# A change to a kernel

A Trainium2 kernel in raw Bass. Each change is traced through the code before it is run; then its result is given, and at the end why.

## The inputs

From the reference program:

~~~python
D_MODEL = 1024
BATCH = 1
SEQ = 256
DEPTH = 2
HEAD_DIM = 64
ATTN_SCALE = HEAD_DIM ** -0.5
SWA_HEADS = D_MODEL // 128
SWA_KV_HEADS = SWA_HEADS // 4
SWA_GROUP = SWA_HEADS // SWA_KV_HEADS
SWA_WINDOW = 128
SWA_BLOCK = 128
SC_WIDTH = D_MODEL // 2
SC_KSIZE = 3
MOBA_HEADS = D_MODEL // 128
MOBA_BLOCK = 256
MOBA_TOPK = 3
MOBA_QCHUNK = 32
N_ALIBI_HEADS = SWA_HEADS + MOBA_HEADS
FFN_HIDDEN = -(-8 * D_MODEL // (3 * 256)) * 256
ALPHA = (2 * DEPTH) ** 0.25
BETA = (8 * DEPTH) ** -0.25
LN_EPS = 1e-5
A_Q = SWA_HEADS * HEAD_DIM
A_KV = SWA_KV_HEADS * HEAD_DIM
C_QKV = MOBA_HEADS * HEAD_DIM
PROJ_SIZES = (A_Q, A_KV, A_KV,
              SC_WIDTH, SC_WIDTH, SC_WIDTH,
              C_QKV, C_QKV, C_QKV,
              D_MODEL, D_MODEL, D_MODEL)
PROJ_SPLITS = tuple(int(s) for s in np.cumsum(PROJ_SIZES)[:-1])
PROJ_WIDTH = int(sum(PROJ_SIZES))
GRID_W = 64
CTX_LEN = 256
N_MIXERS = 2
N_A_LAYERS = (DEPTH + 1) // 2
N_B_LAYERS = DEPTH // 2
CHUNK = 64
def setup_inputs(seed=0):
    out = dict(first_inputs(seed))
    for name, value in second_inputs(seed + 1).items():
        if name != "x":
            out[name + "_2"] = value
    return out
def setup_inputs(seed=0):
    import zlib
    import numpy as np
    out = dict(_drawn_inputs(seed))
    spreads = {}
    factors = {'attn_sinks': 8.0,
     'norm_mix_g_2': 5.526,
     'norm_ffn_g_2': 5.124,
     'final_norm_g_2': 2.714,
     'mlstm_conv_b_2': 8.0,
     'mlstm_igate_b_2': 8.0,
     'mlstm_head_norm_g_2': 8.0,
     'ret_group_norm_g_2': 8.0}
    for name, (base, spread) in spreads.items():
        noise = np.random.default_rng([zlib.crc32(name.encode()), seed]).standard_normal(out[name].shape)
        drawn = base * np.exp(spread * noise) if base else spread * noise
        out[name] = jnp.asarray(drawn.astype(out[name].dtype))
    for name, factor in factors.items():
        out[name] = (out[name] * factor).astype(out[name].dtype)
    return out
~~~

## The kernel

This version passes the check below. Parts that the changes do not touch are left out, as marked.

~~~python
import concourse.bass as bass
from concourse import mybir
from contextlib import ExitStack
F32 = mybir.dt.float32
U32 = mybir.dt.uint32
ALU = mybir.AluOpType
ACT = mybir.ActivationFunctionType
X_AXIS = mybir.AxisListType.X
P = 128
D = 1024
KT = D // P
SEQ = 256
TT = SEQ // P
DEPTH = 2
ALPHA = (2 * DEPTH) ** 0.25
# ... lines 16 to 21 left out
HALF = 512
HIDDEN = 2816
FFN_TILES = HIDDEN // P
RING = 6
PANEL = 4096
# ... lines 27 to 35 left out
class BankPlan:
    REL, EV, TICK, HOLD = "rel", "ev", "tick", "hold"
# ... lines 38 to 76 left out
    def full(self, stage, key, i=0):
        _, v, per, _, _ = self.units[stage, key]
        return i * per + v
    def free(self, stage, key, i=0):
        _, _, _, u, per = self.units[stage, key]
        return i * per + (u + 1)
    def emptied(self, stage, key, i=0):
# ... lines 84 to 87 left out
        self.eng, self.sem, self.n = eng, sem, 0
# ... lines 89 to 92 left out
def view(ap, *dims):
    names = "abcd"[:len(dims)]
    return ap.rearrange(f"p ({' '.join(names)}) -> p {' '.join(names)}", **dict(zip(names[1:], dims[1:])))
# ... lines 96 to 100 left out
SEVEN = (1, 6, 5, 2, 3, 7, 4)
# ... lines 102 to 105 left out
    banks = (("A", (5, 6)), ("B", (3, 7)), ("C", (1, 2)), ("D", (4,)))
# ... lines 107 to 128 left out
def out_steps(tiles):
    R, last, steps = BankPlan.REL, tiles[-1], []
# ... lines 131 to 141 left out
    banks = (("A", (5, 6)), ("B", (3, 7)), ("C", (1, 2)), ("D", (4,)))
    return [banks[n] for n in (2, 0, 1, 3)] if i == 0 else banks
def plan_second(banks):
    R = BankPlan.REL
# ... lines 146 to 154 left out
        for key in BESIDE0.get(h, ()):
# ... lines 156 to 172 left out
        for key in BESIDE1.get(h, ()):
# ... lines 174 to 191 left out
def plan_moe(banks, layer):
    R, EV = BankPlan.REL, BankPlan.EV
# ... lines 194 to 198 left out
    for kind, e in expert_steps():
        if kind in "guy" and besides(layer, kind, e):
            order += [BankPlan.TICK, (kind, e)]
        elif kind in "guy":
# ... lines 203 to 212 left out
def second_block(nc, ctx, banks, I, K, out, S):
    def sb(name, shape, dt=F32):
        return ctx.enter_context(nc.sbuf_tensor(name, shape, dt))
    def sem(name):
        return ctx.enter_context(nc.semaphore(name))
    ring, arena, ht, x, c, lnp, const, st = (S[n] for n in ("ring", "arena", "ht", "x", "c", "lnp", "const", "st"))
# ... lines 219 to 221 left out
    psum, pe_done, panel_in = S["psum"], S["pe_done"], S["panel_in"]
# ... lines 223 to 323 left out
    def sync(sp, load_panel):
# ... lines 325 to 331 left out
        def experts(layer):
# ... lines 333 to 339 left out
            for kind, e in rest[:3] + [("u", 1)] + rest[3:]:
# ... lines 341 to 353 left out
                for h in range(2):
# ... lines 355 to 357 left out
                    sp.dma_start(view(ring[:, slot, :], PANEL // D, D), rows[:, 4 * h:4 * h + 4, :]
                                 ).then_inc(panel_in[slot], 32)
# ... lines 360 to 375 left out
    def gpsimd(pool):
# ... lines 377 to 391 left out
        for h in range(HEADS):
            if h == 1:
                pool.wait_ge(pe_done, banks.full("mix0", ("aT",)))
# ... lines 395 to 397 left out
        pool.wait_ge(pe_done, banks.full("mix0", ("o", 1, 3)))
# ... lines 399 to 404 left out
        pool.wait_ge(pe_done, banks.full("mix1", ("hT", LAT, 3)))
        pool.dma_start(arena[:, 12288:14848], K["ret"]).then_inc(Q["ret_loaded"], 16)
        pool.dma_start(arena[:, 14848:15360], K["rope"]).then_inc(Q["ret_loaded"], 16)
        pool.wait_ge(pe_done, banks.full("mix1", ("g", 1, 3)))
        pool.dma_start(gb[:, LAT, :], mods_rows[1, 0:1, 0:D].to_broadcast([P, D])).then_inc(gb_in, 16)
        pool.wait_ge(pe_done, banks.full("exp1", ("g", 1)))
        pool.dma_start(c[:, 0, :], I["final_norm_g_2"].rearrange("(a d) -> a d", a=1).to_broadcast([P, D])
                       ).then_inc(Q["gain_loaded"], 16)
    def tensor(pe):
        mm, panel, state, transposes = nc.tensor.matmul, S["panel"], S["state"], S["transposes"]
        open_bank, wait_emptied = S["open_bank"], S["wait_emptied"]
# ... lines 416 to 424 left out
        def factors(c, k, slot, made_left, made_right):
            row = view(slot[:, 4 * (c in (2, 4)) + k, :], 2, 2, P)[:, :, 1 if c in (4, 7) else 0, :]
            left = made_left[c][:, k] if c in made_left else row
            a = SEQ * (c == 3)
            right = made_right[c][:, k, :] if c in made_right else hT[:, 4 * (c in (2, 3)) + k, a:a + SEQ]
            return left, right
        def project(stage, keys, slot, lhs):
            for t, key in keys:
                bank = open_bank(pe, stage, key)
                for k in range(KT):
                    last = mm(bank, lhs[:, k, P * t:P * t + P], slot[:, k, :], start=k == 0, stop=k == KT - 1)
                last.then_inc(pe_done, 1)
# ... lines 437 to 445 left out
        for i in range(4):
# ... lines 447 to 449 left out
            for name, two in unit_banks(i):
                bank = open_bank(pe, "mix0", ("qk", i, name))
                for j, c in enumerate(two):
# ... lines 453 to 456 left out
                    for k in range(4):
                        left, right = factors(c, k, slot, qk_left, qk_right)
# ... lines 459 to 462 left out
        bank = open_bank(pe, "mix0", ("gr",))
# ... lines 464 to 467 left out
        bank = open_bank(pe, "mix0", ("rb",))
# ... lines 469 to 476 left out
        def key_value(i):
# ... lines 478 to 480 left out
            for name, two in unit_banks(i):
                bank = open_bank(pe, "mix1", ("kv", i, name))
                for j, c in enumerate(two):
# ... lines 484 to 488 left out
                    for k in range(4):
                        left, right = factors(c, k, state["kv"], kv_left, kv_right)
# ... lines 491 to 507 left out
        bank = open_bank(pe, "mix0", ("rbb",))
# ... lines 509 to 511 left out
        bank = open_bank(pe, "mix0", ("aT",))
# ... lines 513 to 770 left out
    def scalar(act):
        step, full_bank, wait_emptied = S["astep"], S["full_bank"], S["wait_emptied"]
# ... lines 773 to 802 left out
        def take(stage, key, dst, func=ACT.Copy, part=None, scale=1.0, i=0):
            bank, freed = full_bank(act, stage, key, i)
            bank = bank if part is None else bank[:, 0:part]
            if len(dst.shape) == 3:
                bank = view(bank, dst.shape[1], dst.shape[2])
            A(dst, bank, func, scale=scale).then_inc(freed, 1)
# ... lines 809 to 823 left out
        act.wait_ge(S["x_ready"], TT * DEPTH + 1)
# ... lines 825 to 847 left out
        for kind, n, t in BEFORE0:
            gate_out(n, t)
        bank, freed = full_bank(act, "mix0", ("aT",))
# ... lines 851 to 854 left out
        for h in range(HEADS + 1):
            if h < HEADS:
                w = wbuf[h % 2]
                act.wait_ge(rows_in[h % 2], 16 * (h // 2 + 1))
                if h >= 2:
                    act.wait_ge(pe_done, banks.full("mix0", ("h", h - 2, 3)))
# ... lines 861 to 958 left out
        step(A(logg_t, logg_t, ACT.Exp, scale=-1.0))
# ... lines 960 to 964 left out
        act.wait_ge(pe_done, banks.full("mix1", ("kv", 5, "D")))
        def ret_gate(n, t):
            take("mix1", ("g", n, t), rg[:, t - 2, HALF * n:HALF * n + HALF], ACT.Silu)
        for h in range(HEADS + 1):
            if h < HEADS:
                if h >= 2:
                    act.wait_ge(pe_done, banks.full("mix1", ("o", h - 2)))
# ... lines 972 to 1003 left out
    def vector(dve):
        V = nc.vector
        step, full_bank, wait_emptied = S["vstep"], S["full_bank"], S["wait_emptied"]
        TS, STT, TTo = V.tensor_scalar, V.scalar_tensor_tensor, V.tensor_tensor
# ... lines 1008 to 1038 left out
        def diagonals(stage, layer, part, src):
            buf = gate_diag_of(stage)
            for m, (s, n) in enumerate((s, n) for s in src for n in range(2)):
                if m >= buf.shape[1]:
                    dve.wait_ge(pe_done, banks.full(stage, ("gbc", src[(m - 2) // 2], m % 2)))
# ... lines 1044 to 1046 left out
        def tiles_out(layer, src, tiles, gates):
# ... lines 1048 to 1050 left out
            for t in tiles:
# ... lines 1052 to 1055 left out
                for n in range(2):
# ... lines 1057 to 1059 left out
                    wait_emptied(dve, stage, ("wo", n, t))
# ... lines 1061 to 1094 left out
        def query_key_panel(n):
            n_panel = banks.stage_panels["mix0"][0] + n
            dve.wait_ge(panel_in[n_panel % RING], 32 * (n_panel // RING + 1))
            w = view(ring[:, n_panel % RING, :], KT, 2, 2, P)
            return [w[:, 4 * c:4 * c + 4, :, r, :] for c in range(2) for r in range(2)]
        b11, b12, b21, b22 = (hT[:, 4 * r:4 * r + 4, SEQ * c:SEQ * c + SEQ] for r in range(2) for c in range(2))
        a11, a21, a12, a22 = query_key_panel(0)
        TTo(qk_right[5], b12, b11, ALU.subtract).then_inc(Q["h0_sums_ready"], 1)
        TTo(qk_left[5], a21, a22, ALU.add).then_inc(Q["qk_sums_ready"], 1)
        dve.wait_ge(Q["h0_sums_ready"], 1)
        TTo(qk_right[6], b22, qk_right[5], ALU.subtract).then_inc(Q["h0_sums_ready"], 1)
        dve.wait_ge(Q["qk_sums_ready"], 1)
        TTo(qk_left[6], qk_left[5], a11, ALU.subtract).then_inc(Q["qk_sums_ready"], 1)
        dve.wait_ge(Q["qk_sums_ready"], 2)
        TTo(qk_left[3], a12, qk_left[6], ALU.subtract).then_inc(Q["qk_sums_ready"], 1)
        TTo(qk_right[7], b22, b12, ALU.subtract).then_inc(Q["h0_sums_ready"], 1)
        TTo(a21, a11, a21, ALU.subtract).then_inc(Q["qk_sums_ready"], 1)
        dve.wait_ge(Q["h0_sums_ready"], 2)
        TTo(qk_right[4], qk_right[6], b21, ALU.subtract).then_inc(Q["h0_sums_ready"], 1)
# ... lines 1114 to 1132 left out
        def second_sums():
            dve.wait_ge(pe_done, banks.full("mix0", ("qk", 1, "A")) + 1)
            a11, a21, a12, a22 = query_key_panel(1)
            TTo(qk_left[5], a21, a22, ALU.add).then_inc(Q["qk_sums_ready"], 1)
            dve.wait_ge(Q["qk_sums_ready"], 5)
            TTo(qk_left[6], qk_left[5], a11, ALU.subtract).then_inc(Q["qk_sums_ready"], 1)
            dve.wait_ge(Q["qk_sums_ready"], 6)
            TTo(qk_left[3], a12, qk_left[6], ALU.subtract).then_inc(Q["qk_sums_ready"], 1)
            TTo(a21, a11, a21, ALU.subtract).then_inc(Q["qk_sums_ready"], 1)
        def query_key_parts(i):
# ... lines 1143 to 1157 left out
            TTo(to[1][0], sum_167, part[4], ALU.subtract).then_inc(freed["D"], 1)
# ... lines 1159 to 1183 left out
        bank, freed = full_bank(dve, "mix0", ("gr",))
        TS(gate_rows, bank, gate_bias, None, ALU.add).then_inc(freed, 1)
        wait_emptied(dve, "mix0", ("gr",))
        bank, freed = full_bank(dve, "mix0", ("rb",))
# ... lines 1188 to 1191 left out
        STT(out=t_rows[64:128, :], in0=gate_rows[64:128, :], scalar=-1.0, in1=gate_rows[64:128, :], op0=ALU.mult,
            op1=ALU.max).then_inc(Q["abs_ready"], 1)
        step(V.memset(one_rows, 1.0))
        dve.wait_ge(Q["softplus_ready"], 1)
        step(STT(out=lf_rows[0:64, :], in0=gate_rows[64:128, :], scalar=0.0, in1=t_rows[64:128, :], op0=ALU.min,
                 op1=ALU.subtract))
# ... lines 1198 to 1206 left out
        step(STT(out=b_rows[0:64, :], in0=b_rows[0:64, :], scalar=-1.0, in1=lf_rows[0:64, :], op0=ALU.mult,
                 op1=ALU.subtract))
# ... lines 1209 to 1211 left out
        bank, freed = full_bank(dve, "mix0", ("rbb",))
# ... lines 1213 to 1304 left out
        def moe(layer):
# ... lines 1306 to 1320 left out
            TTo(lv, lv, spread(mx, EXPERTS), ALU.subtract).then_inc(Q["shift_ready"], 1)
# ... lines 1322 to 1443 left out
        def key_value_sums(n):
            n_panel = banks.stage_panels["mix1"][0] + 2 + n
            dve.wait_ge(panel_in[n_panel % RING], 32 * (n_panel // RING + 1))
            if n:
                dve.wait_ge(pe_done, banks.full("mix1", ("kv", 2 * n - 1, "A")) + 1)
            w = view(ring[:, n_panel % RING, :], KT, 2, 2, P)
            a11, a21, a12, a22 = (w[:, 4 * c:4 * c + 4, :, r, :] for c in range(2) for r in range(2))
            s1, s2, s4 = (kv_left[m] for m in (5, 6, 3))
            TTo(s1, a21, a22, ALU.add).then_inc(Q["kv_sums_ready"], 1)
            dve.wait_ge(Q["kv_sums_ready"], 4 * n + 1)
            TTo(s2, s1, a11, ALU.subtract).then_inc(Q["kv_sums_ready"], 1)
            dve.wait_ge(Q["kv_sums_ready"], 4 * n + 2)
            TTo(s4, a12, s2, ALU.subtract).then_inc(Q["kv_sums_ready"], 1)
            TTo(a21, a11, a21, ALU.subtract).then_inc(Q["kv_sums_ready"], 1)
        def key_value_parts(i):
# ... lines 1459 to 1472 left out
            TTo(kv_tile(i, 1, 0), sum_167, part[4], ALU.subtract).then_inc(freed["D"], 1)
# ... lines 1474 to 1478 left out
        b11, b12, b21, b22 = (hT[:, 4 * r:4 * r + 4, SEQ * c:SEQ * c + SEQ] for r in range(2) for c in range(2))
        for n, (out, in0, in1) in enumerate(((kv_right[5], b12, b11), (kv_right[6], b22, kv_right[5]),
                                             (kv_right[7], b22, b12), (kv_right[4], kv_right[6], b21))):
            TTo(out, in0, in1, ALU.subtract).then_inc(Q["hT_sums_ready"], 1)
# ... lines 1483 to 1485 left out
        STT(out=logg_t, in0=logg, scalar=-1.0, in1=logg, op0=ALU.mult, op1=ALU.max).then_inc(Q["logg_abs_ready"], 1)
# ... lines 1487 to 1504 left out
        STT(out=logg, in0=logg, scalar=0.0, in1=logg_t, op0=ALU.min, op1=ALU.subtract).then_inc(Q["logg_ready"], 1)
# ... lines 1506 to 1572 left out
        bank, freed = full_bank(dve, "mix1", ("yT", 3))
# ... lines 1574 to 1579 left out
        for t in range(TT):
            STT(out=x[:, t, :], in0=x[:, t, :], scalar=rs[:, 2 + t:3 + t], in1=c[:, 0, :], op0=ALU.mult,
                op1=ALU.mult).then_inc(Q["final_ready"], 1)
    return {"sync": sync, "gpsimd": gpsimd, "tensor": tensor, "scalar": scalar, "vector": vector}
def program(nc, I, K, out):
    banks = BankPlan()
    R, EV = BankPlan.REL, BankPlan.EV
# ... lines 1587 to 1590 left out
    def sevens(q, count=1):
        steps = []
        for n in range(q, q + count):
            for name, _ in product_banks(n):
                steps += [("sv", n, name)] + [BankPlan.TICK] * (name == "A")
            steps += [R]
        return steps
    def branch(kind):
        return [(f"m{kind}", m) for m in range(4)] + [R]
    layer = [(BankPlan.HOLD, BANKS - 1, ("adaG",))] + [("xT", t, m) for t in range(TT) for m in range(2)]
    layer += sevens(FIRST["b"]) + [("par",)] + sevens(FIRST["b"] + 1, 2)
    layer += [("aq", 0), ("aq", 1), R, ("ak",), ("av",), R, EV] + [("sa", h) for h in range(HEADS)]
    layer += sevens(FIRST["cq"]) + sevens(FIRST["ck"]) + [EV] + [("cv", 0), ("cv", 1), R] + [("sc", h) for h in range(HEADS)]
# ... lines 1604 to 1610 stand in the diff
        layer += {0: [("adaT", 0)], 1: [("adaT", 1)], 2: [("adaT", 2)], 6: [("adaG",), R], 8: [("adaGT",)]}.get(p, [])
    layer += [EV] * 4 + [("dn", c) for c in SEVEN] + [R]
# ... lines 1613 to 1619 stand in the diff
        plan_second(banks)
    w_in, w_out = I["w_in"], I["w_out"]
    ctx = ExitStack()
    with ctx:
        def sb(name, shape, dt=F32):
            return ctx.enter_context(nc.sbuf_tensor(name, shape, dt))
        def sem(name):
            return ctx.enter_context(nc.semaphore(name))
        ring = sb("ring", [P, RING, PANEL])
        arena = sb("arena", [P, 16384])
        ht = sb("ht", [P, 4096])
# ... lines 1631 to 1646 left out
        psum = ctx.enter_context(nc.psum_tensor("psum", [P, BANKS, HALF], F32))
# ... lines 1648 to 1653 left out
        gate_a = view(ht[:, 2048:4096], 8, SEQ)
# ... lines 1655 to 1661 left out
        ada_acc, ada_g = view(spare[:, :], 2, 2, HALF), arena[:, 8448:8704]
# ... lines 1663 to 1665 left out
        S_PLACES = [
            [ht[:, 2048:3072], ht[:, 3072:4096], c[:, 0, :]],
            [arena[:, 3072:4096], arena[:, 4096:5120], arena[:, 5120:6144]],
            [ht[:, 2048:3072], ht[:, 3072:4096], arena[:, 6912:7936]],
# ... lines 1670 to 1687 left out
        def tiles_of(q):
            if q < 3:
                four = bpart[:, q]
            elif q < 5:
                four = (cq, ck)[q - 3]
            elif q < FIRST["ff"]:
# ... lines 1694 to 1698 left out
                    ((0, 6656), (1, 6784), (2, 9472), (3, 6912), (10, 6656), (11, 6784))}
        hid_sums = view(arena[:, 9984:14208], 3, PAIRS, P)
        w_sums = [[view(spare[:, 0:1024], 2, HALF), view(spare[:, 1024:2048], 2, HALF), view(arena[:, 14208:15232], 2, HALF)],
# ... lines 1702 to 1708 stand in the diff
        par_rows, par2_rows = par_both[:, 0:128], par_both[:, 128:256]
        rmax, nmax, sums, recip, sink_e = (st[:, 16 * n:16 * n + 16] for n in range(5))
        nsink = st[:, 80:96]
# ... lines 1712 to 1716 left out
        panel_in = [sem(f"panel_in_{s}") for s in range(RING)]
        pe_done = sem("pe_done")
        bank_free = [sem(f"bank_free_{b}") for b in range(BANKS)]
        dve_step, act_step = sem("dve_step"), sem("act_step")
        x_loaded, const_loaded, par_loaded = sem("x_loaded"), sem("const_loaded"), sem("par_loaded")
        dist_loaded, par_rest_loaded = sem("dist_loaded"), sem("par_rest_loaded")
        const_rest_loaded = sem("const_rest_loaded")
        sinks_loaded, ln1_loaded, ln2_loaded = sem("sinks_loaded"), sem("ln1_loaded"), sem("ln2_loaded")
        x_ready, x1_ready, cT_ready = sem("x_ready"), sem("x1_ready"), sem("cT_ready")
        sinks_used, c_cols_ready = sem("sinks_used"), sem("c_cols_ready")
        yb_ready, merged_ready = sem("yb_ready"), sem("merged_ready")
        nmax_ready = {k: sem(f"nmax_{k}_ready") for k in "ac"}
        exp_ready = {k: sem(f"exp_{k}_ready") for k in "ac"}
        probs_ready = {k: sem(f"probs_{k}_ready") for k in "ac"}
        var_ready, std_ready = sem("var_ready"), sem("std_ready")
        out_stored, sil_ready = sem("out_stored"), sem("sil_ready")
# ... lines 1733 to 1738 stand in the diff
        ada_bias_loaded, ada_b_ready = sem("ada_bias_loaded"), sem("ada_b_ready")
        mods_saved, mods_ffn_loaded, ffn_par_loaded = sem("mods_saved"), sem("mods_ffn_loaded"), sem("ffn_par_loaded")
        S = dict(locals())
# ... lines 1742 to 1753 left out
        def open_bank(pe, stage, key, i=0):
            b = banks.bank(stage, key)
            pe.wait_ge(bank_free[b], banks.free(stage, key, i))
            return psum[:, b, :]
        def full_bank(eng, stage, key, i=0):
            eng.wait_ge(pe_done, banks.full(stage, key, i))
            b = banks.bank(stage, key)
            return psum[:, b, :], bank_free[b]
        def wait_emptied(eng, stage, key, i=0):
            eng.wait_ge(bank_free[banks.bank(stage, key)], banks.emptied(stage, key, i))
        S.update(open_bank=open_bank, full_bank=full_bank, wait_emptied=wait_emptied)
# ... lines 1765 to 1819 left out
        def _(sp):
            def load_panel(n, width, parts):
                if n >= RING:
                    first, _, _ = banks.release[n - RING]
                    sp.wait_ge(pe_done, first)
                slot = view(ring[:, n % RING, :], PANEL // width, width)
                for where, src in parts:
                    where = where if isinstance(where, tuple) else (slice(0, P), where)
                    sp.dma_start(slot[where], src).then_inc(panel_in[n % RING], 32 // len(parts))
# ... lines 1829 to 1836 left out
            else:
                sp.wait_ge(x_ready, 6)
# ... lines 1839 to 1841 left out
        def _(pool):
            for dst, at, src in par_parts[4:]:
                pool.dma_start(dst[at:at + src.shape[0], :], src).then_inc(par_rest_loaded, 16)
            for l in range(DEPTH):
                if l:
                    pool.wait_ge(sinks_used, l)
                pool.dma_start(sinks, I["attn_sinks"][l:l + 1, :].to_broadcast([P, HEADS])).then_inc(sinks_loaded, 16)
                if l == 0:
# ... lines 1850 to 1855 stand in the diff
                pool.dma_start(gain_ffn[:, l, :], I["norm_ffn_g_2"][l].rearrange("(p j) -> p j", p=P)).then_inc(ffn_par_loaded, 16)
                pool.wait_ge(probs_ready["c"], l + 1)
                for q in range(4):
# ... lines 1859 to 1871 left out
                pool.wait_ge(x1_ready, 2 * l + 2)
                for m, w in enumerate(("ln2_g", "ln2_b")):
                    pool.dma_start(lnp[:, m, :], I[w][l:l + 1, :].to_broadcast([P, D])).then_inc(ln2_loaded, 16)
                pool.wait_ge(pe_done, banks.full("layer", ("sv", SEVENS - 1, "D"), l))
# ... lines 1876 to 1879 left out
        def _(pe):
            mm = nc.tensor.matmul
            state = {"panel": banks.stage_panels["layer"][0]}
            def panel(i, width):
                n = state["panel"]
                state["panel"] += 1
                per = state.get("per", 0)
                pe.wait_ge(panel_in[n % RING], i * (32 * per // RING) + 32 * (n // RING + 1))
                return view(ring[:, n % RING, :], PANEL // width, width)
# ... lines 1889 to 1896 left out
            for l in range(DEPTH):
# ... lines 1898 to 1926 left out
                def factor_pair(q, c, k, u, slot):
                    w = slot[:, 4 * (c in (2, 4)) + k, SEQ * u:SEQ * u + SEQ]
                    left_made, right_made = left_sums(q), right_sums(q)
                    left = left_made[c][:, k, u, :] if c in left_made else w[:, P:SEQ] if c in (4, 7) else w[:, 0:P]
# ... lines 1931 to 1933 left out
                def seven_products(q):
                    slot = panel(l, HALF)
                    for name, two in product_banks(q):
                        bank = open_bank(pe, "layer", ("sv", q, name), l)
                        for j, c in enumerate(two):
# ... lines 1939 to 1944 left out
                            for u in range(2):
                                for k in range(4):
                                    left, right = factor_pair(q, c, k, u, slot)
# ... lines 1948 to 1995 left out
                def project(keys, slot, lhs, k_tiles=KT):
                    for t, key in enumerate(keys):
                        bank = open_bank(pe, "layer", key, l)
                        for k in range(k_tiles):
                            last = mm(bank, lhs[:, k, P * t:P * t + P], slot[:, k, :], start=k == 0, stop=k == k_tiles - 1)
                        last.then_inc(pe_done, 1)
# ... lines 2002 to 2031 left out
                project_T(("mb",), panel(l, D), yb, tiles=4, k_tiles=4)
# ... lines 2033 to 2036 left out
                project_T(("ma",), panel(l, D), ya, tiles=4, k_tiles=4)
# ... lines 2038 to 2041 left out
                wait_emptied(pe, "layer", ("cv", 1), l)
                attend_values("c", lambda r, g: 2 * r + g, zc, cv, lambda h: 64 * h)
                wait_emptied(pe, "layer", ("pvc", 3), l)
# ... lines 2045 to 2052 stand in the diff
                    bank = open_bank(pe, "layer", ("ada", p), l)
                    for k in range(KT):
                        for j in range(4):
# ... lines 2056 to 2061 left out
                transpose_x("x1T", x1_ready, 0)
                ada(0)
                ada(1)
                transpose_x("x1T", x1_ready, 1)
                ada(2)
                turned_x("x1T")
                for p in range(PAIRS):
# ... lines 2069 to 2073 left out
                    if p == 8:
                        wait_emptied(pe, "layer", ("adaG",), l)
                        transposes("layer", ("adaGT",), [ada_g[:, P * j:P * j + P] for j in range(2)], l)
                def factors(c, i, slot, sums):
                    a11, a12, a22 = hid[:, 2 * i, 0:P], hid[:, 2 * i + 1, 0:P], hid[:, 2 * i + 1, P:SEQ]
# ... lines 2079 to 2081 left out
                    b11, t1 = slot[:, 2 * r, 0:HALF], slot[:, 2 * r, HALF:D]
                    b21, b22 = slot[:, 2 * r + 1, 0:HALF], slot[:, 2 * r + 1, HALF:D]
                    t3, t2, t4 = (e[:, r, :] for e in sums)
                    return {1: (a11, b11), 2: (a12, b21), 3: (s4, b22), 4: (a22, t4), 5: (s1, t1), 6: (s2, t2),
                            7: (s3, t3)}[c]
                slots = [panel(l, D)]
                pe.wait_ge(hid_sums_ready, l * 2 + 1)
                down = {}
                for d in range(4):
# ... lines 2091 to 2093 left out
                    for c in SEVEN:
                        if d == 0:
                            down[c] = open_bank(pe, "layer", ("dn", c), l)
                        for i in (2 * d, 2 * d + 1):
                            left, right = factors(c, i, slots[d], w_sums[d % 3])
# ... lines 2099 to 2103 left out
                for c in SEVEN:
                    for i in range(8, PAIRS):
                        left, right = factors(c, i, slots[i // 2], w_sums[i // 2 % 3])
# ... lines 2107 to 2117 left out
        def _(act):
# ... lines 2119 to 2124 left out
            for l in range(DEPTH):
                def take(key, dst, func=ACT.Copy, part=None):
                    bank, freed = full_bank(act, "layer", key, l)
                    bank = bank if part is None else bank[:, 0:part]
                    if len(dst.shape) == 3:
                        bank = view(bank, dst.shape[1], dst.shape[2])
                    A(dst, bank, func).then_inc(freed, 1)
# ... lines 2132 to 2165 left out
                for m in range(2):
                    take(("aq", m), aq[:, 2 * m:2 * m + 2, :])
                take(("ak",), ak, part=SEQ)
                take(("av",), av, part=SEQ)
# ... lines 2170 to 2175 left out
                for t in range(TT):
                    take(("cv", t), cv[:, t, :])
# ... lines 2178 to 2191 left out
                sigmoid(10)
                def root(n, t):
                    act.wait_ge(var_ready, 4 * l + 2 * n + t + 1)
# ... lines 2195 to 2200 stand in the diff
                ada_out(0)
                ada_out(1)
# ... lines 2203 to 2217 stand in the diff
                    ada_out(p)
                root(1, 1)
                act.wait_ge(mods_saved, l * 64 + 64)
# ... lines 2221 to 2223 left out
        def _(dve):
# ... lines 2225 to 2227 left out
            TS, STT, TTo = V.tensor_scalar, V.scalar_tensor_tensor, V.tensor_tensor
# ... lines 2229 to 2235 left out
            for m in range(TT):
                V.memset(st[:, 240 + m:241 + m], 0.0).then_inc(x_ready, 1)
            dve.wait_ge(const_loaded, 16)
            for l in range(DEPTH):
                def weight_sums(q):
                    n_panel = SEVEN_PANELS[q]
                    dve.wait_ge(panel_in[n_panel % RING], l * (32 * LAYER_PANELS // RING) + 32 * (n_panel // RING + 1))
                    if q == FIRST["ga"]:
                        dve.wait_ge(pe_done, banks.full("layer", ("pta", 7), l))
                    elif q not in (0, FIRST["ff"]):
                        dve.wait_ge(pe_done, banks.full("layer", ("sv", q - 1, "A"), l) + 1)
                    w = view(ring[:, n_panel % RING, :], KT, 2, 2, P)
                    a11, a21, a12, a22 = (w[:, 4 * c:4 * c + 4, :, r, :] for c in range(2) for r in range(2))
# ... lines 2249 to 2251 left out
                    TTo(s1, a21, a22, ALU.add).then_inc(sums_ready, 1)
                    dve.wait_ge(sums_ready, at + 1)
                    TTo(s2, s1, a11, ALU.subtract).then_inc(sums_ready, 1)
                    dve.wait_ge(sums_ready, at + 2)
                    TTo(s4, a12, s2, ALU.subtract).then_inc(sums_ready, 1)
                    TTo(a21, a11, a21, ALU.subtract).then_inc(sums_ready, 1)
                def parts(q):
# ... lines 2259 to 2273 left out
                    TTo(to[:, :, 1, 0:P], sum_167, part[4], ALU.subtract).then_inc(freed["D"], 1)
                def quarters():
                    return [xT[:, 4 * r:4 * r + 4, P * c:P * c + P] for r in range(2) for c in range(2)]
                def input_sums():
# ... lines 2278 to 2280 left out
                    b11, b12, b21, b22 = quarters()
                    made = right_sums(0)
                    for n, (out, in0, in1) in enumerate(((made[5], b12, b11), (made[6], b22, made[5]), (made[7], b22, b12),
                                                         (made[4], made[6], b21))):
                        TTo(out, in0, in1, ALU.subtract).then_inc(x_sums_ready, 1)
                        dve.wait_ge(x_sums_ready, 8 * l + (n + 1))
                def ada_sums(i, k0, k1):
                    n_panel = ADA_PANELS[i]
                    dve.wait_ge(panel_in[n_panel % RING], l * (32 * LAYER_PANELS // RING) + 32 * (n_panel // RING + 1))
# ... lines 2290 to 2362 left out
                step(STT(out=nmax, in0=rmax, scalar=-SCALE, in1=nsink, op0=ALU.mult, op1=ALU.min))
                TTo(recip, nmax, nsink, ALU.subtract).then_inc(nmax_ready["a"], 1)
# ... lines 2365 to 2386 left out
                def merge(kind, gate, first=False):
                    for m in range(4):
                        bank, freed = full_bank(dve, "layer", (f"m{kind}", m), l)
                        dve.wait_ge(gate_ready, 6 * l + (FIRST[f"g{kind}"] - FIRST["gb"] + m // 2 + 1))
                        g, o = gate[:, 2 * m:2 * m + 2, :], merged[:, 2 * m:2 * m + 2, :]
                        TTo(o if first else g, g, view(bank, 2, SEQ), ALU.mult).then_inc(freed, 1)
                        wait_emptied(dve, "layer", (f"m{kind}", m), l)
                        if not first:
# ... lines 2395 to 2400 stand in the diff
                ada_sums(3, 0, 4)
                weight_sums(8)
# ... lines 2403 to 2413 left out
                def ada_biased():
                    wait_emptied(dve, "layer", ("adaG",), l)
                    dve.wait_ge(ada_bias_loaded, l * 64 + 64)
                    for q in range(4):
                        r = slice(32 * q, 32 * q + 6)
                        TTo(ada_b[r, :], ada_g[r, :], ada_bias[r, :], ALU.add).then_inc(ada_b_ready, 1)
                def ada_columns():
                    bank, freed = full_bank(dve, "layer", ("adaGT",), l)
                    for n in range(2):
                        for h in range(2):
                            q = 2 * n + h
                            rows = view(bank[:, 0:SEQ], 2, P)[:, :, 32 * q:32 * q + 6].rearrange("p j a -> p a j")
# ... lines 2426 to 2439 stand in the diff
                def layer_norm(n, t, loaded, done):
                    V.memset(st[:, 255:256], 0.0)
                    step(V.bn_aggr(mv[:, t, :], bst[:, t, :, :]))
                    TS(rstd[:, t:t + 1], mv[:, t, 1:2], LN_EPS, None, ALU.add).then_inc(var_ready, 1)
                    dve.wait_ge(loaded, l * 32 + 32)
                    step(STT(out=x[:, t, :], in0=x[:, t, :], scalar=mv[:, t, 0:1], in1=lnp[:, 0, :], op0=ALU.subtract,
                             op1=ALU.mult))
                    dve.wait_ge(std_ready, 4 * l + 2 * n + t + 1)
# ... lines 2448 to 2463 stand in the diff
                    V.tensor_copy(mods_now[:, 4 * p:4 * p + 4, :], view(bank[:, 0:P], 4, 32)[:, :, 0:2]).then_inc(freed, 1)
                def x_sums_made():
# ... lines 2466 to 2468 left out
                    b11, b12, b21, b22 = quarters()
                    made = right_sums(FIRST["ff"])
                    for n, (out, in0, in1) in enumerate(((made[7], b22, b12), (b12, b12, b11), (made[6], b22, b12),
                                                         (made[4], made[6], b21))):
                        TTo(out, in0, in1, ALU.subtract).then_inc(x_sums_ready, 1)
# ... lines 2474 to 2477 left out
                def turned(a, b):
                    h4 = hid.rearrange("p (i c) n -> p i c n", c=2)[:, a:b]
                    a11, a21, a12, a22 = (h4[:, :, c, P * r:P * r + P] for c in range(2) for r in range(2))
                    s1, s2, s4 = (hid_sums[:, m, a:b, :] for m in range(3))
                    step(TTo(s1, a21, a22, ALU.add))
                    step(TTo(s2, s1, a11, ALU.subtract))
                    TTo(a21, a11, a21, ALU.subtract)
                    TTo(s4, a12, s2, ALU.subtract).then_inc(hid_sums_ready, 1)
                def down_sums(d):
                    n_panel = DOWN_PANEL + d
                    dve.wait_ge(panel_in[n_panel % RING], l * (32 * LAYER_PANELS // RING) + 32 * (n_panel // RING + 1))
# ... lines 2489 to 2491 left out
                    w4 = view(ring[:, n_panel % RING, :], 2, 2, D)[:, 0:n]
                    b11, b12, b21, b22 = (w4[:, :, c, HALF * m:HALF * m + HALF] for c in range(2) for m in range(2))
                    t3, t2, t4 = (e[:, 0:n, :] for e in w_sums[d % 3])
                    TTo(t3, b22, b12, ALU.subtract)
                    step(TTo(b12, b12, b11, ALU.subtract))
                    step(TTo(t2, b22, b12, ALU.subtract))
                    TTo(t4, b21, t2, ALU.subtract).then_inc(w_sums_ready, 1)
                def down_full(d):
                    first, per, _ = banks.release[DOWN_PANEL + d]
# ... lines 2501 to 2519 left out
                dve.wait_ge(pe_done, banks.full("layer", ("sv", SEVENS - 1, "D"), l))
# ... lines 2521 to 2536 left out
                for t in range(TT):
                    ins = STT(out=ctx_rs[:, t:t + 1], in0=mv[:, t, 0:1], scalar=mv[:, t, 0:1], in1=mv[:, t, 1:2],
                              op0=ALU.mult, op1=ALU.add)
                step(ins)
# ... lines 2541 to 2575 stand in the diff
                for p in (3, 10, 11):
                    wait_emptied(dve, "layer", ("adaT", p), l)
            if second:
# ... lines 2579 to 2623 left out
    arrays, I, K = {}, {}, {}
# ... lines 2625 to 2627 left out
        I[name] = nc.dram_tensor(f"in_{name}", a.shape, mybir.dt.from_np(a.dtype), kind="ExternalInput").ap()
# ... lines 2629 to 2635 left out
~~~

## The check

Each version is built for the chip and then run in the instruction-level simulator with its race detector on. The run must end, and the outputs must be finite and agree with the reference within bounds. A version can fail by a data race, a semaphore race, a deadlock, NaN or inf, wrong values, a read of memory that it has not written, or a refusal by the build. The simulator fills memory that was never written with NaN and refuses most reads of bytes that still belong to an earlier tile. The race detector takes semaphore waits and drains, with what follows from them, as order. Queue order serves between TensorE's matmuls and transposes, except in the row-tile case below; on another engine it does not order a compute instruction's write after an earlier compute instruction's read, whatever the distance. It also counts as data races, when nothing orders them, two engines on one PSUM bank and 32-partition quadrant, reads included; two matmuls from different row tiles of one tiling mode into one bank and quadrant; and two Pool instructions in which different Q7 cores both read or both write the same 16 partitions, the cores being counted from each operand's start partition. A wait on an engine's compute instruction covers its earlier compute instructions. Most reads of SBUF or PSUM bytes last written under another tensor's name are refused, padding included.

## Change 1, to the kernel above

~~~diff
--- before.py
+++ after.py
@@ -1604,7 +1604,7 @@
     layer += sevens(FIRST["gb"], 2) + attend("a") + branch("b") + [EV]
     layer += sevens(FIRST["ga"], 2) + branch("a") + [EV]
     layer += sevens(FIRST["gc"], 2) + attend("c") + branch("c") + [EV]
-    layer += [("wo", 0, 0), ("wo", 0, 1), R, ("wo", 1, 0), ("wo", 1, 1), R]
+    layer += [("wo", c) for c in SEVEN] + [R, R]
     layer += [("x1T", 0, 0), ("x1T", 0, 1), ("ada", 0), R, ("ada", 1), R, ("x1T", 1, 0), ("x1T", 1, 1), ("ada", 2), R]
     for p in range(PAIRS):
         layer += sevens(FIRST["ff"] + p)
@@ -1613,7 +1613,7 @@
     layer += [R, ("ada", 3), R, ("ada", 10), R, ("ada", 11), R, ("adaT", 3), ("adaT", 10), ("adaT", 11)]
     banks.plan("layer", layer, DEPTH)
     LAYER_PANELS = banks.stage_panels["layer"][1]
-    ADA_PANELS, DOWN_PANEL = (5, 8, 13, 17, 21, 34), 39
+    ADA_PANELS, OUT_PANEL, DOWN_PANEL = (5, 8, 13, 17, 21, 34), 22, 39
     SEVEN_PANELS = (0, 1, 2, 6, 7, 10, 11, 14, 15, 18, 19, 27, 28, 29, 30, 31, 32, 33, 35, 36, 37, 38)
     assert LAYER_PANELS % RING == 0
     if not BLOCK1_ONLY:
@@ -1702,7 +1702,9 @@
                   [view(ht[:, 1024 * m:1024 * m + 1024], 2, HALF) for m in range(3)],
                   [view(arena[:, 6912 + 1024 * m:7936 + 1024 * m], 2, HALF) for m in range(3)]]
         part_1, part_12 = arena[:, 5632:6144], arena[:, 6144:6656]
-        part_5 = ht[:, 3072:3584]
+        part_5 = [arena[:, 4608:5120], ht[:, 3072:3584]]
+        out_left = {5: view(arena[:, 3072:3584], 4, P), 6: view(arena[:, 3584:4096], 4, P), 3: view(arena[:, 4096:4608], 4, P)}
+        out_right = {6: view(ht[:, 2048:4096], 4, HALF), 7: view(arena[:, 10752:12800], 4, HALF), 4: view(arena[:, 0:2048], 4, HALF)}
         xT = view(ht[:, 0:2048], KT, SEQ)
         merged = c[:, :, :].rearrange("p t (k s) -> p (t k) s", s=SEQ)
         par_both = sb("par_both", [P, 256])
@@ -1733,6 +1735,8 @@
         ada_step, ada_ready = sem("ada_step"), sem("ada_ready")
         x_sums_ready, sums_ready, first_ready = sem("x_sums_ready"), sem("sums_ready"), sem("first_ready")
         gate_ready = sem("gate_ready")
+        gate_a_merged = sem("gate_a_merged")
+        out_left_ready, out_right_ready = sem("out_left_ready"), sem("out_right_ready")
         hid_sums_ready, w_sums_ready = sem("hid_sums_ready"), sem("w_sums_ready")
         ctx_loaded, ctx_ms_ready = sem("ctx_loaded"), sem("ctx_ms_ready")
         ctx_rms_ready, ctx_inv_ready = sem("ctx_rms_ready"), sem("ctx_inv_ready")
@@ -1850,6 +1854,21 @@
                     pool.wait_ge(panel_in[0], 32)
                     pool.dma_start(arena[:, 15360:16128], K["dist"]).then_inc(dist_loaded, 16)
                     pool.dma_start(const[:, 128:904], K["const"][:, 128:904]).then_inc(const_rest_loaded, 16)
+                for n_panel in (OUT_PANEL, OUT_PANEL + 1):
+                    pool.wait_ge(panel_in[n_panel % RING], l * (32 * LAYER_PANELS // RING) + 32 * (n_panel // RING + 1))
+                w1, w2 = (view(ring[:, n % RING, :], KT, HALF) for n in (OUT_PANEL, OUT_PANEL + 1))
+                b11, b21, b12, b22 = w1[:, 0:4, :], w1[:, 4:8, :], w2[:, 0:4, :], w2[:, 4:8, :]
+                sub = nc.gpsimd.tensor_tensor
+                pool.wait_ge(pe_done, banks.full("layer", ("ma", 3), l))
+                sub(out_right[7], b22, b12, ALU.subtract).then_inc(out_right_ready, 1)
+                pool.wait_ge(out_right_ready, 4 * l + 1)
+                sub(b12, b12, b11, ALU.subtract).then_inc(out_right_ready, 1)
+                pool.wait_ge(out_right_ready, 4 * l + 2)
+                pool.wait_ge(gate_a_merged, l + 1)
+                sub(out_right[6], b22, b12, ALU.subtract).then_inc(out_right_ready, 1)
+                pool.wait_ge(out_right_ready, 4 * l + 3)
+                pool.wait_ge(pe_done, banks.full("layer", ("ptc", 7), l))
+                sub(out_right[4], b21, out_right[6], ALU.subtract).then_inc(out_right_ready, 1)
                 pool.wait_ge(pe_done, banks.full("layer", ("sv", FIRST["ff"] - 1, "D"), l))
                 for m, w in enumerate(("ln1_g", "ln1_b")):
                     pool.dma_start(lnp[:, m, :], I[w][l:l + 1, :].to_broadcast([P, D])).then_inc(ln1_loaded, 16)
@@ -2045,8 +2064,20 @@
                 project_T(("mc",), panel(l, D), yc, tiles=4, k_tiles=4)
                 ada_rows_of(4)
                 pe.wait_ge(merged_ready, l + 1)
-                for n in range(2):
-                    project([("wo", n, 0), ("wo", n, 1)], panel(l, HALF), merged)
+                b1, b2 = panel(l, HALF), panel(l, HALF)
+                for c in SEVEN:
+                    bank = open_bank(pe, "layer", ("wo", c), l)
+                    if c in (5, 6, 3, 7):
+                        pe.wait_ge(out_left_ready, 4 * l + {5: 1, 6: 2, 3: 3, 7: 4}[c])
+                    if c in (7, 5, 6, 4):
+                        pe.wait_ge(out_right_ready, 4 * l + {7: 1, 5: 2, 6: 3, 4: 4}[c])
+                    for k in range(4):
+                        a = P * (c in (4, 7))
+                        left = out_left[c][:, k, :] if c in out_left else merged[:, 4 * (c in (2, 4)) + k, a:a + P]
+                        whole = b2 if c in (3, 5) else b1
+                        right = out_right[c][:, k, :] if c in out_right else whole[:, 4 * (c in (2, 3)) + k, :]
+                        last = mm(bank, left, right, start=k == 0, stop=k == 3)
+                    last.then_inc(pe_done, 1)
                 pe.wait_ge(cT_ready, l + 1)
                 def ada(p):
                     slot = panel(l, HALF)
@@ -2195,6 +2226,8 @@
                     A(rstd[:, t:t + 1], rstd[:, t:t + 1], ACT.Sqrt).then_inc(std_ready, 1)
                 def ada_out(p):
                     take(("ada", p), ada_rows[p], part=P)
+                for c, part in ((1, part_1), (5, part_5[0])):
+                    take(("wo", c), part, part=HALF)
                 root(0, 0)
                 take_x("x1T", 0)
                 root(0, 1)
@@ -2203,15 +2236,15 @@
                 take_x("x1T", 1)
                 ada_out(2)
                 for p in range(PAIRS):
+                    if p == 7:
+                        take(("adaG",), ada_g, part=SEQ)
                     first_product(FIRST["ff"] + p)
                     for name in "ABCD":
                         wait_emptied(act, "layer", ("sv", FIRST["ff"] + p, name), l)
                     A(ff[:, 0], ff[:, 0], ACT.Silu).then_inc(sil_ready, 1)
-                    if p == 7:
-                        take(("adaG",), ada_g, part=SEQ)
                 act.wait_ge(ctx_ms_ready, l + 1)
                 A(st[:, 4:6], st[:, 4:6], ACT.Sqrt).then_inc(ctx_rms_ready, 1)
-                for n, part in ((1, part_1), (5, part_5)):
+                for n, part in ((1, part_1), (5, part_5[1])):
                     take(("dn", n), part, part=HALF)
                 root(1, 0)
                 for p in (3, 10, 11):
@@ -2395,6 +2428,9 @@
                             ins = TTo(o, o, g, ALU.add)
                             if kind == "c" and m == 3:
                                 ins.then_inc(merged_ready, 1)
+                            elif kind == "a" and m == 3:
+                                ins.then_inc(gate_a_merged, 1)
+                                dve.wait_ge(gate_a_merged, l + 1)
                             else:
                                 step(ins)
                 merge("b", gate_bc, first=True)
@@ -2426,14 +2462,24 @@
                             ins = V.tensor_copy(view(mods_now[:, 16:40, n], 6, 2, 2)[:, :, h, :], rows)
                     ins.then_inc(freed, 1)
                     wait_emptied(dve, "layer", ("adaGT",), l)
-                def add_residual(keys):
-                    for key in keys:
-                        bank, freed = full_bank(dve, "layer", key, l)
-                        t, n = (key[2], key[1]) if key[0] == "wo" else key[1:]
-                        xs = x[:, t, HALF * n:HALF * n + HALF]
-                        STT(out=xs, in0=xs, scalar=ALPHA, in1=bank, op0=ALU.mult, op1=ALU.add).then_inc(freed, 1)
-                    for key in keys:
+                dve.wait_ge(merged_ready, l + 1)
+                a11, a21, a12, a22 = (merged[:, 4 * n:4 * n + 4, P * r:P * r + P] for n in range(2) for r in range(2))
+                TTo(out_left[5], a21, a22, ALU.add).then_inc(out_left_ready, 1)
+                dve.wait_ge(out_left_ready, 4 * l + 1)
+                TTo(out_left[6], out_left[5], a11, ALU.subtract).then_inc(out_left_ready, 1)
+                dve.wait_ge(out_left_ready, 4 * l + 2)
+                TTo(out_left[3], a12, out_left[6], ALU.subtract).then_inc(out_left_ready, 1)
+                TTo(a21, a11, a21, ALU.subtract).then_inc(out_left_ready, 1)
+                x00, x01, x10, x11 = (x[:, t, HALF * n:HALF * n + HALF] for t in range(TT) for n in range(2))
+                def scaled(xs, part):
+                    step(STT(out=xs, in0=xs, scalar=ALPHA, in1=part, op0=ALU.mult, op1=ALU.add))
+                def plus(key, out, xs, last=True):
+                    bank, freed = full_bank(dve, "layer", key, l)
+                    if last:
+                        TTo(out, xs, bank, ALU.add).then_inc(freed, 1)
                         wait_emptied(dve, "layer", key, l)
+                    else:
+                        step(TTo(out, xs, bank, ALU.add))
                 def stats(t, halves):
                     for m in halves:
                         step(V.bn_stats(bst[:, t, m, :], x[:, t, HALF * m:HALF * m + HALF]))
@@ -2448,16 +2494,31 @@
                     step(V.reciprocal(rstd[:, t:t + 1], rstd[:, t:t + 1]))
                     STT(out=x[:, t, :], in0=x[:, t, :], scalar=rstd[:, t:t + 1], in1=lnp[:, 1, :], op0=ALU.mult,
                         op1=ALU.add).then_inc(done, 1)
-                add_residual([("wo", 0, 0), ("wo", 0, 1)])
-                for t in range(TT):
-                    stats(t, (0,))
+                def first_half(kind):
+                    wait_emptied(dve, "layer", (kind, 1), l)
+                    scaled(x00, part_1)
+                    plus((kind, 6), part_12, part_1)
+                    for xs in (x01, x10, x11):
+                        scaled(xs, part_12)
+                def second_half(kind, n, loaded, done):
+                    wait_emptied(dve, "layer", (kind, 5), l)
+                    for xs in (x01, x11):
+                        step(TTo(xs, xs, part_5[n], ALU.add))
+                    plus((kind, 2), x00, x00)
+                    stats(0, (0,))
+                    plus((kind, 3), x01, x01)
+                    stats(0, (1,))
+                    layer_norm(n, 0, loaded, done)
+                    plus((kind, 7), x11, x11, last=False)
+                    stats(1, (1,))
+                    plus((kind, 7), x10, x10)
+                    plus((kind, 4), x10, x10)
+                    stats(1, (0,))
+                    layer_norm(n, 1, loaded, done)
+                first_half("wo")
+                dve.wait_ge(out_right_ready, 4 * l + 4)
                 weight_sums(FIRST["ff"])
-                add_residual([("wo", 1, 0)])
-                stats(0, (1,))
-                layer_norm(0, 0, ln1_loaded, x1_ready)
-                add_residual([("wo", 1, 1)])
-                stats(1, (1,))
-                layer_norm(0, 1, ln1_loaded, x1_ready)
+                second_half("wo", 0, ln1_loaded, x1_ready)
                 dve.wait_ge(x1_ready, 2 * l + 2)
                 def mods_out(p):
                     bank, freed = full_bank(dve, "layer", ("adaT", p), l)
@@ -2541,35 +2602,8 @@
                 TS(ctx_rs, ctx_rs, RMS_EPS, None, ALU.add).then_inc(ctx_ms_ready, 1)
                 dve.wait_ge(ctx_rms_ready, l + 1)
                 V.reciprocal(ctx_rs, ctx_rs).then_inc(ctx_inv_ready, 1)
-                x00, x01, x10, x11 = (x[:, t, HALF * n:HALF * n + HALF] for t in range(TT) for n in range(2))
-                def scaled(xs, part):
-                    step(STT(out=xs, in0=xs, scalar=ALPHA, in1=part, op0=ALU.mult, op1=ALU.add))
-                def plus(out, xs, c, last=True):
-                    bank, freed = full_bank(dve, "layer", ("dn", c), l)
-                    if last:
-                        TTo(out, xs, bank, ALU.add).then_inc(freed, 1)
-                        wait_emptied(dve, "layer", ("dn", c), l)
-                    else:
-                        step(TTo(out, xs, bank, ALU.add))
-                wait_emptied(dve, "layer", ("dn", 1), l)
-                scaled(x00, part_1)
-                plus(part_12, part_1, 6)
-                for xs in (x01, x10, x11):
-                    scaled(xs, part_12)
-                wait_emptied(dve, "layer", ("dn", 5), l)
-                for xs in (x01, x11):
-                    step(TTo(xs, xs, part_5, ALU.add))
-                plus(x00, x00, 2)
-                stats(0, (0,))
-                plus(x01, x01, 3)
-                stats(0, (1,))
-                layer_norm(1, 0, ln2_loaded, x_ready)
-                plus(x11, x11, 7, last=False)
-                stats(1, (1,))
-                plus(x10, x10, 7)
-                plus(x10, x10, 4)
-                stats(1, (0,))
-                layer_norm(1, 1, ln2_loaded, x_ready)
+                first_half("dn")
+                second_half("dn", 1, ln2_loaded, x_ready)
                 dve.wait_ge(x_ready, 2 * l + 4)
                 for p in (3, 10, 11):
                     mods_out(p)
~~~

### Trace

1. Hunks in order.
- Plan: four `("wo", n, t)` units become seven `("wo", c)` units with `[R, R]`. `OUT_PANEL` = 22.
- Buffers: `part_5` becomes a pair. `out_left` takes arena 3072:4608. `out_right` takes ht 2048:4096, arena 10752:12800 and arena 0:2048.
- Semaphores: `gate_a_merged`, `out_left_ready`, `out_right_ready`.
- Pool: four subtractions per layer over panels 22 and 23.
- PE: seven products of 4 matmuls.
- ACT: takes `wo` 1 and 5; moves the `adaG` take ahead of p == 7.
- DVE: an increment at the end of merge "a", left sums, `first_half`/`second_half` shared with `dn`, and a wait before `weight_sums(FIRST["ff"])`.

2. Is the algebra right? `merged` is [P, 8, 256]. With n outer and r inner, a11 = k 0..3 tokens 0..127, a21 = k 0..3 tokens 128..255, a12 and a22 = k 4..7.
- Left sums: s1 = a21+a22, s2 = s1−a11, s4 = a12−s2, and a21 becomes a11−a21.
- Right factors: t3 = b22−b12, t1 = b12−b11 in place, t2 = b22−t1, and `out_right[4]` = b21−t2, a sign-flipped t4.
- Operands: c=1 a11·b11; 2 a12·b21; 3 s4·b22 (`whole = b2`, index 4+k); 4 a22·(b21−t2), with a = 128; 5 s1·t1 (b2, 0+k); 6 s2·t2; 7 s3·t3.
- Outputs: x00 gets p1+p2, x01 p1+p6+p5+p3, x10 p1+p6+p7+p4, x11 p1+p6+p5+p7. These are Winograd's four quarters with the sign of p4 absorbed.

3. Are 22 and 23 the right panels? `SEVEN_PANELS` puts gc at 18 and 19. `mc` takes 20, `ADA_PANELS[4]` is 21, `wo` takes 22 and 23, ada 0..2 take 24..26, and ff starts at 27, as listed. The panel count is unchanged, since two R remain. Slots are 4 and 5. Pool waits for `32 * (22 // 6 + 1)` = 128 on each, plus the per-layer base, the same expression as `weight_sums`.

4. Can the slots be reloaded under Pool? Panels 28 and 29 wait for the release count, which follows unit `("wo", 4)`. PE's c=4 waits for `out_right_ready` 4l+4, after all four Pool instructions. A wait on an engine's compute instruction covers its earlier compute instructions, so Pool's reads and its write of b12 precede the reload.

5. Pool against itself. The Trainium skill warns that consecutive Pool instructions are no barrier between cores. Sub 2 writes b12 after waiting 4l+1, so sub 1 has read it. Sub 3 waits 4l+2 and sub 4 waits 4l+3. All operands start at partition 0 and lie in SBUF, hence legal for GpSimd.

6. PE against these. Order 1, 6, 5, 2, 3, 7, 4. c=6 waits left 2 and right 3; c=5 waits 1 and 2, already met; c=3 waits left 3; c=7 waits left 4 and right 1; c=4 waits right 4. For l=1 every threshold gains 4, matching four increments per layer. c=1 and c=2 read a11, a12, b11 and b21, none overwritten. The in-place write of a21 follows `wait_ge(out_left_ready, 4l+2)`, which covers the read by s1.

7. `out_right[6]` lies on `gate_a` (ht 2048:4096). The last reader is `TTo(o, o, g, ALU.add)` of merge "a", m = 3, which now increments `gate_a_merged`; Pool waits l+1. The earlier m steps are waited by `step`. The replaced `step(ins)` wait is restored by `dve.wait_ge(gate_a_merged, l + 1)`.

8. Could the first ff weight sums destroy t2? One entry of `S_PLACES` is ht 2048:4096 plus arena 6912:7936. The choice per q is left out. If it is that entry, PE's read of t2 is finished because `first_half` waits for `wo` 6, and Pool's read in sub 4 is finished by `dve.wait_ge(out_right_ready, 4 * l + 4)`. Both readers are covered.

9. `out_right[4]` (arena 0:2048) waits for `ptc` 7; `out_right[7]` waits for `ma` 3. The previous owners are on left-out lines, so no fault is assertable there. The next visible users: `hid_sums` (arena 9984:14208) is written by DVE after its own waits on `wo` 7 and 4. `out_left` and `part_5[0]` are written only after `merged_ready`, which follows every `mc` unit and therefore PE's earlier reads.

10. Drains. ACT frees units 1 and 5; DVE frees 6, 2, 3, 7 (second use only) and 4: one increment per unit. `plus(..., last=False)` on 7 does not free it, and the second `plus` does. DVE waits for ACT's writes through `wait_emptied` of 1 and 5, and each x update is followed by `step` or `wait_emptied` before its statistics.

11. Is there a cycle? PE's seven products need left sums (DVE after merge c) and right sums (Pool). Pool needs panels 22 and 23, `ma`, `gate_a_merged` and `ptc`, all earlier in PE and DVE order. Panel 23 needs panel 17 released, before gc. DVE's `weight_sums` needs panel 27, which needs panel 21, released before `wo`. `layer_norm` needs `ln1_loaded`; Pool now loads it after sub 4, which waits on nothing from that norm. ACT takes `wo` 1 and 5 before `root(0, 0)`, which DVE reaches later. With bank 7 held by `adaG`, seven banks serve seven units.

12. The `adaG` take. PE closes `("adaG",)` after pair 6 and before pair 7, and ACT formerly waited for pair 7's first product before it. Taking it earlier waits on strictly less PE work than pair 7's first product, which ACT waits for next anyway, so here it adds no cycle. The `ada_g` range 8448:8704 touches none of the new buffers.

13. Removed code. `add_residual` waits are replaced by `plus`; the `dn` sequence is textually the old one with `part_5[1]` = ht 3072:3584 as before. ACT's new loop variable `c` becomes local there; whether a left-out ACT line reads the buffer `c` is not shown.

14. Weighing. No printed line yields a fault. The riskiest access is Pool's t2 over `gate_a` and the ff sums after it; `gate_a_merged` closes one side and the DVE wait on `out_right_ready` 4l+4 the other. The residual risk is a race with an unseen owner of arena 10752:12800 or 0:2048. The forecast is a pass.

Verdict before the run: it passes the check (chance of passing: 77 in 100).

### Result

The version passed the check. It also gave the right result on a Trainium2 chip.

## Why change 1 passed

A near version failed with a data race:

~~~text
RaceCondition: Single-core race (core 0)
WRITE(ht) without proper synchronization with prior op READ(ht) which is DVE instruction #253, but this WRITE is only synchronized with DVE instructions through #252.
Prior Instruction I-14303 : DVE TensorTensor wait:S[bank_free_5]>=13 out=[dt.float32@c_set+1536:[[2048, 128], [1, 512]]] in=[dt.float32@c_set+1536:[[2048, 128], [1, 512]], dt.float32@ht_set+3584:[[4096, 128], [1, 512]]] op=AluOpType.add  update:S[dve_step]++1
[cut]
~~~

From that version to this one:

~~~diff
--- before.py
+++ after.py
@@ -1736,4 +1736,5 @@
         x_sums_ready, sums_ready, first_ready = sem("x_sums_ready"), sem("sums_ready"), sem("first_ready")
         gate_ready = sem("gate_ready")
+        gate_a_merged = sem("gate_a_merged")
         out_left_ready, out_right_ready = sem("out_left_ready"), sem("out_right_ready")
         hid_sums_ready, w_sums_ready = sem("hid_sums_ready"), sem("w_sums_ready")
@@ -1864,6 +1865,5 @@
                 sub(b12, b12, b11, ALU.subtract).then_inc(out_right_ready, 1)
                 pool.wait_ge(out_right_ready, 4 * l + 2)
-                for m in range(4):
-                    wait_emptied(pool, "layer", ("ma", m), l)
+                pool.wait_ge(gate_a_merged, l + 1)
                 sub(out_right[6], b22, b12, ALU.subtract).then_inc(out_right_ready, 1)
                 pool.wait_ge(out_right_ready, 4 * l + 3)
@@ -2429,4 +2429,7 @@
                             if kind == "c" and m == 3:
                                 ins.then_inc(merged_ready, 1)
+                            elif kind == "a" and m == 3:
+                                ins.then_inc(gate_a_merged, 1)
+                                dve.wait_ge(gate_a_merged, l + 1)
                             else:
                                 step(ins)
@@ -2514,4 +2517,5 @@
                     layer_norm(n, 1, loaded, done)
                 first_half("wo")
+                dve.wait_ge(out_right_ready, 4 * l + 4)
                 weight_sums(FIRST["ff"])
                 second_half("wo", 0, ln1_loaded, x1_ready)
~~~

The easiest place to break was Pool's third subtraction. It writes `out_right[6]` over ht 2048:4096, the bytes of `gate_a`, which DVE reads until the end of merge "a".

The near version had Pool wait with `wait_emptied(pool, "layer", ("ma", m), l)`. That covers the multiply, whose `.then_inc(freed, 1)` frees the bank. The following `TTo(o, o, g, ALU.add)` reads `g` again and increments only `dve_step`.

The message fits exactly. The prior read is an add at ht 3584 = 2048 + 2·3·256, so m = 3, with output at merged offset 1536. It waits on `bank_free_5`, and the write is ordered only through #252, likely the multiply, while the add is #253. The message prints no writer; the repair's new Pool wait on that add stands directly before `sub(out_right[6], b22, b12, ALU.subtract)`, whose output covers those bytes.

Here that last add does `ins.then_inc(gate_a_merged, 1)` and Pool waits `gate_a_merged` ≥ l+1. The adds for m = 0 to 2 are earlier on DVE, and a wait on an engine's compute instruction covers its earlier compute instructions. `dve.wait_ge(gate_a_merged, l + 1)` replaces the wait that `step` gave.

The deciding rule, from the check's text and the message: a bank release orders only work up to the instruction carrying it, not a later reader.

The trace in hindsight. The forecast was right. Step 7 decided it: it named the m = 3 add as the last reader of `gate_a` and `gate_a_merged` as its cover.

Step 12 holds: the take now stands before `first_product` of pair 7, but that pair's drain already waits for a later count of `pe_done` than `adaG`'s, so no wait on PE is added. The plan's order, `adaG` after pair 6, is what supports it.

Steps 8, 9 and 13 rested on left-out lines: the `S_PLACES` choice, earlier owners of arena 0:2048 and 10752:12800, and ACT's use of `c`. Step 11's claim that seven banks serve seven units rests on the unprinted bank allocation. The pass settles these for the simulator, and the chip's output was also right.

To carry over. When another engine reuses a buffer, find the last instruction that reads it and wait on that one; a PSUM bank's release orders only work up to the instruction that carries it, and a later add may still read the SBUF operand.
